# Hybrid layer: gated convolution, rotary windowed attention and expert-choice feed-forward experts

A Trainium2 kernel in raw Bass, and a series of changes to it. Each change is traced through the code, then its result is given.

The kernel takes 512 tokens of width 1024 through a gated convolution and rotary attention over dilated windows, and then through sixteen experts that each pick 64 tokens. Every engine runs its own program, and counting semaphores order them; a `step` helper makes the vector and GPSIMD engines wait for their own instruction where the next one needs it. The sync engine streams weights through a ring of 16 slots. The experts run in eight trips of a pair loop: the vector engine builds `picks` and `gated`, the tensor engine gathers tokens into banks 6 and 7, computes both experts through banks 0 to 5, and scatters results back through banks 6 and 7. The vector engine adds those results into `x_sb`, and a last normalisation writes the output.

## The inputs

The reference program's inputs, by name, type and shape:

~~~text
x: float32 [1, 512, 1024]
positions: int32 [1, 512]
g_mix: float32 [1, 1024]
w_in: float32 [1, 1024, 3072]
conv_w: float32 [1, 3, 512]
g_conv_out: float32 [1, 512]
g_attn_out: float32 [1, 512]
w_out: float32 [1, 1024, 1024]
g_ffn: float32 [1, 1024]
w_router: float32 [1, 1024, 16]
w_gate: float32 [1, 16, 1024, 2048]
w_up: float32 [1, 16, 1024, 2048]
w_down: float32 [1, 16, 2048, 1024]
g_final: float32 [1024]
~~~

## The kernel

This version passes the check below. Parts that the changes do not touch are left out, as marked.

~~~python
import math
from contextlib import ExitStack
import numpy as np
import concourse.bass as bass
from concourse import mybir
P = 128
F32 = mybir.dt.float32
I32 = mybir.dt.int32
ALU = mybir.AluOpType
ACT = mybir.ActivationFunctionType
AX = mybir.AxisListType
HEAD_DIM = 64
ROT_HALF = HEAD_DIM // 8
ROPE_THETA = 500000.0
RMS_EPS = 1e-6
MASKED = -1e30
CAPACITY_FACTOR = 2
PATTERNS = ((128, 1), (512, 4), (2048, 16))
def turn_parts(bits, count):
    left, parts = 2.0 * math.pi, []
    for _ in range(count):
        unit = 2.0 ** (math.floor(math.log2(left)) + 1 - bits)
        parts.append(math.floor(left / unit) * unit)
        left -= parts[-1]
    return (*parts, left)
TURN_PARTS = turn_parts(10, 3)
ROUND = 12582912.0
PI_INSIDE = 3.1415925
def hybrid_layer(nc, x_d, positions_d, g_mix_d, w_in_d, conv_w_d, g_conv_d, g_attn_d, w_out_d,
                 g_ffn_d, w_router_d, w_gate_d, w_up_d, w_down_d, g_final_d, out_d):
    _, S, D = x_d.shape
    _, E, _, F = w_gate_d.shape
    W = D // 2
    NT = S // P
    KD = D // P
    KW = W // P
    NH = W // HEAD_DIM
    CAP = CAPACITY_FACTOR * S // E
    B = 512
    ROUNDS = F // (2 * B)
    PAIRS = E // 2
    TAPS = conv_w_d.shape[1]
    assert S == B and D == 2 * B and CAP == 64 and NH == 2 * KW and TAPS == 3
    RING = 16
    SLOT = 2048
    FRONT_SLOTS = 16
    ROUND_SLOTS = 2 * (D // 256)
    EXPERT_SLOTS = ROUNDS * ROUND_SLOTS + F // 256
    PAIR_SLOTS = 2 * EXPERT_SLOTS
    assert PAIR_SLOTS % RING == 0 and FRONT_SLOTS == RING
    W_IN_COLUMNS = (W, 2 * W, 0, W + 256, 2 * W + 256, 256,
                    5 * W, 5 * W + 256, 3 * W, 3 * W + 256, 4 * W, 4 * W + 256)
    UNITS = KW * NT
    with ExitStack() as es:
        def sb(name, shape, dt=F32):
            return es.enter_context(nc.sbuf_tensor(name, shape, dt))
        def sem(name):
            return es.enter_context(nc.semaphore(name))
        ring = sb("ring", [P, RING, SLOT])
# ... lines 60 to 80 left out
        ZW = S + 2
# ... lines 82 to 118 left out
        bank = es.enter_context(nc.psum_tensor("bank", [P, 8, B], F32))
# ... lines 120 to 142 left out
        sin_ready = sem("sin_ready")
        kT_zeroed = sem("kT_zeroed")
        conv_done = sem("conv_done")
        c_copied = sem("c_copied")
# ... lines 147 to 152 left out
        qk_copied = sem("qk_copied")
        rope_done = sem("rope_done")
        qk_turned = sem("qk_turned")
        qT_ready = sem("qT_ready")
# ... lines 157 to 183 left out
        gated_ready = sem("gated_ready")
        gathered = sem("gathered")
        gated_turned = sem("gated_turned")
        putT_ready = sem("putT_ready")
        xeT_ready = sem("xeT_ready")
        silu_ready = sem("silu_ready")
        hid_ready = sem("hid_ready")
        hid_turned = sem("hid_turned")
        hidT_ready = sem("hidT_ready")
        y_ready = sem("y_ready")
        put_done = sem("put_done")
        x_added = sem("x_added")
        final_ready = sem("final_ready")
        def load_front_slot(eng, n):
            if n < 12:
                col = W_IN_COLUMNS[n]
                src = w_in_d[0, :, col:col + 256].rearrange("(k p) c -> p k c", p=P)
                dst = ring[:, n, :].rearrange("p (k c) -> p k c", k=KD)
            else:
                row = 256 * (n - 12)
                src = w_out_d[0, row:row + 256, :].rearrange("(k p) c -> p k c", p=P)
                dst = ring[:, n, :].rearrange("p (k c) -> p k c", k=2)
            eng.dma_start(dst, src).then_inc(slot_loaded[n], 16)
        def expert_slot_source(e, i):
            if i < ROUNDS * ROUND_SLOTS:
                r, q = divmod(i, ROUND_SLOTS)
                w = (w_gate_d, w_up_d)[q % 2]
                row = 256 * (q // 2)
                src = w[0, e, row:row + 256, 1024 * r:1024 * r + 1024]
            else:
                row = 256 * (i - ROUNDS * ROUND_SLOTS)
                src = w_down_d[0, e, row:row + 256, :]
            return src.rearrange("(k p) c -> p k c", p=P)
        def slot_rows(i):
            return ring[:, i % RING, :].rearrange("p (k c) -> p k c", k=2)
        block = es.enter_context(nc.Block())
        @block.sync
        def _(sp):
            for t in range(NT):
                sp.dma_start(x_sb[:, t, :], x_d[0, P * t:P * t + P, :]).then_inc(x_loaded[t], 16)
            for n in range(FRONT_SLOTS):
                load_front_slot(sp, n)
            with sp.Fori(0, PAIRS) as pair:
                for i in range(PAIR_SLOTS):
                    sp.wait_ge(slots_used, pair * PAIR_SLOTS + (i + 1))
                    dst = slot_rows(i)
                    src = expert_slot_source(pair * 2 + i // EXPERT_SLOTS, i % EXPERT_SLOTS)
                    sp.dma_start(dst, src).then_inc(slot_loaded[i % RING], 16)
            for t in range(NT):
                sp.wait_ge(final_ready, t + 1)
                sp.dma_start(out_d[0, P * t:P * t + P, :], h2[:, t, :]).then_inc(out_stored, 16)
            sp.wait_ge(out_stored, 16 * NT)
        @block.gpsimd
        def _(pool):
            steps = [0]
            def step(ins):
                steps[0] += 1
                ins.then_inc(pool_step, 1)
                pool.wait_ge(pool_step, steps[0])
            step(pool.memset(ident[:, :], 0.0))
            pool.affine_select(out=ident[:, :], in_=ident[:, :], compare_op=ALU.not_equal, fill=1.0,
                               base=0, pattern=[[-1, P]], channel_multiplier=1).then_inc(consts_ready, 1)
            pool.memset(ones[:, :], 1.0).then_inc(consts_ready, 1)
            freqs = np.float32(ROPE_THETA) ** (-np.arange(ROT_HALF, dtype=np.float32) / np.float32(ROT_HALF))
            for i in range(ROT_HALF):
                pool.memset(inv_freq[:, i:i + 1], float(freqs[i])).then_inc(consts_ready, 1)
            pool.iota(dist.bitcast(I32), pattern=[[-1, 2 * S - P]], base=S - P,
                      channel_multiplier=1).then_inc(consts_ready, 1)
            pool.iota(slot_ids[:, :], pattern=[[1, CAP]], base=1, channel_multiplier=0,
                      allow_small_or_imprecise_dtypes=True).then_inc(consts_ready, 1)
            pool.wait_ge(xn_turned, 2 * NT)
            pool.wait_ge(strip_ready, 1)
            pool.memset(kT[64:128, 0], 0.0).then_inc(kT_zeroed, 1)
            pool.memset(kT[0:64, 1], 0.0).then_inc(kT_zeroed, 1)
            pool.wait_ge(kT_zeroed, 2)
            for m in range(KW):
                pool.wait_ge(y_conv_ready, m + 1)
                dst = conv_sq if m == 0 else conv_sq1
                step(pool.tensor_tensor(dst, yT_conv[:, m, :], yT_conv[:, m, :], ALU.mult))
                if m:
                    step(pool.tensor_tensor(conv_sq, conv_sq, conv_sq1, ALU.add))
            pool.sem_inc(conv_sq_ready, 1)
            pool.wait_ge(scores_done, 2 * UNITS)
            for m in range(KW):
                pool.wait_ge(y_attn_ready, NT * (m + 1))
                dst = attn_sq if m == 0 else attn_sq1
                step(pool.tensor_tensor(dst, yT_attn[:, m, :], yT_attn[:, m, :], ALU.mult))
                if m:
                    step(pool.tensor_tensor(attn_sq, attn_sq, attn_sq1, ALU.add))
            pool.sem_inc(attn_sq_ready, 1)
        @block.scalar
        def _(act):
            act.dma_start(g_mix, g_mix_d[0].partition_broadcast(P)).then_inc(g_mix_loaded, 16)
            act.dma_start(gain_rows[0:12, :], conv_w_d[0].rearrange("w (c p) -> (w c) p", p=P)).then_inc(rows_loaded, 16)
            act.dma_start(gain_rows[12:16, :], g_conv_d[0].rearrange("(c p) -> c p", p=P)).then_inc(rows_loaded, 16)
            act.dma_start(gain_rows[16:20, :], g_attn_d[0].rearrange("(c p) -> c p", p=P)).then_inc(rows_loaded, 16)
            act.dma_start(pos_int.bitcast(I32), positions_d[0].rearrange("(t p) -> t p", p=P)).then_inc(rows_loaded, 16)
            act.dma_start(router[:, :].rearrange("p (k e) -> p k e", k=KD),
                          w_router_d[0].rearrange("(k p) e -> p k e", p=P)).then_inc(router_loaded, 16)
            roots = [0]
            def root(width):
                n = roots[0]
                roots[0] += 1
                act.wait_ge(var_ready, n + 1)
                act.activation(norm[:, n, 1, 0:width], norm[:, n, 0, 0:width], ACT.Sqrt).then_inc(root_ready, 1)
            def turned_half(t):
                act.wait_ge(xn_turned, 2 * t + 1)
                act.activation(hT[:, 0:4, P * t:P * t + P],
                               bank[:, 2 * t, :].rearrange("p (k s) -> p k s", k=4), ACT.Copy).then_inc(hT_ready, 1)
# ... lines 293 to 300 left out
            for m in range(KW):
# ... lines 302 to 305 left out
                if m == 0:
                    act.wait_ge(turns_ready, 1)
                    act.activation(sin_cos[:, :], reduced[:, :], ACT.Sin).then_inc(sin_ready, 1)
            def qT_copy(t):
                act.wait_ge(qk_turned, 2 * t + 1)
                act.activation(qT[:, :, P * t:P * t + P],
                               bank[:, 6, :].rearrange("p (m s) -> p m s", m=KW), ACT.Copy).then_inc(qT_ready, 1)
# ... lines 313 to 354 left out
            with act.Fori(0, PAIRS) as pair:
                act.wait_ge(gathered, pair * 2 + 1)
                act.activation(xeT[:, 0:4, :], bank[:, 6, :].rearrange("p (k s) -> p k s", k=4),
                               ACT.Copy).then_inc(xeT_ready, 1)
                for j in range(2):
# ... lines 360 to 365 left out
                    for r in range(ROUNDS):
                        act.wait_ge(hid_turned, pair * 4 + (2 * j + r + 1))
                        dst = hidT[:, 8 * r:8 * r + 8, :].rearrange("p (c b) s -> p b c s", c=2)
                        src = bank[:, 5, :].rearrange("p (b c s) -> p b c s", b=4, c=2)
                        act.activation(dst, src, ACT.Copy).then_inc(hidT_ready, 1)
                    act.wait_ge(slots_used, pair * PAIR_SLOTS + (FRONT_SLOTS + EXPERT_SLOTS * (j + 1)))
                    act.activation(y_pair[CAP * j:CAP * j + CAP, 0:512], bank[0:64, 4, :],
                                   ACT.Copy).then_inc(y_ready, 1)
            for t in range(NT):
                act.wait_ge(x_added, 2 * NT * (PAIRS - 1) + 2 * t + 2)
                act.activation(h2[:, t, :], x_sb[:, t, :], ACT.Square,
                               accum_out=sums[:, 2 * NT + t:2 * NT + t + 1]).then_inc(squared, 1)
                root(1)
        @block.vector
        def _(dve):
            steps = [0]
            norms = [0]
            def step(ins):
                steps[0] += 1
                ins.then_inc(dve_step, 1)
                dve.wait_ge(dve_step, steps[0])
            def inverse_root(total, count, width):
                n = norms[0]
                norms[0] += 1
                var, rt, inv, tmp = (norm[:, n, i, 0:width] for i in range(4))
                dve.tensor_scalar(var, total, 1.0 / count, RMS_EPS, ALU.mult, ALU.add).then_inc(var_ready, 1)
                dve.wait_ge(root_ready, n + 1)
                step(dve.reciprocal(inv, rt))
                step(dve.tensor_tensor(tmp, inv, inv, ALU.mult))
                step(dve.tensor_tensor(tmp, tmp, var, ALU.mult))
                step(dve.tensor_scalar(tmp, tmp, -0.5, 1.5, ALU.mult, ALU.add))
                step(dve.tensor_tensor(inv, inv, tmp, ALU.mult))
                return inv
            dve.wait_ge(rows_loaded, 64)
            dve.tensor_copy(pos_rows, pos_int.bitcast(I32)).then_inc(pos_ready, 1)
            dve.wait_ge(rows_turned, 2)
            dve.tensor_copy(columns[:, :], bank[:, 7, 0:24]).then_inc(columns_ready, 1)
            def turned_half(t):
                dve.wait_ge(xn_turned, 2 * t + 2)
                dve.tensor_copy(hT[:, 4:8, P * t:P * t + P],
                                bank[:, 2 * t + 1, :].rearrange("p (k s) -> p k s", k=4)).then_inc(hT_ready, 1)
# ... lines 407 to 421 left out
            for i in range(2):
                step(dve.tensor_scalar(turns[:, half * i:half * i + half], angles[:, :],
                                       1.0 / (2.0 * math.pi), 0.25 * i, ALU.mult, ALU.add))
            step(dve.tensor_scalar(turns[:, :], turns[:, :], ROUND, None, ALU.add))
            step(dve.tensor_scalar(turns[:, :], turns[:, :], ROUND, None, ALU.subtract))
            for i in range(2):
                dst = reduced[:, half * i:half * i + half]
                src = angles[:, :]
                for part in TURN_PARTS:
                    step(dve.scalar_tensor_tensor(out=dst, in0=turns[:, half * i:half * i + half], scalar=-part,
                                                  in1=src, op0=ALU.mult, op1=ALU.add))
                    src = dst
            step(dve.tensor_scalar(reduced[:, half:2 * half], reduced[:, half:2 * half], math.pi / 2, None, ALU.add))
            dve.tensor_scalar(reduced[:, :], reduced[:, :], PI_INSIDE, -PI_INSIDE,
                              ALU.min, ALU.max).then_inc(turns_ready, 1)
# ... lines 437 to 440 left out
            for (window, dil), far in list(zip(PATTERNS, reach))[1:]:
# ... lines 442 to 445 left out
                step(dve.tensor_tensor(strip[:, :], strip[:, :], mask_a, ALU.add))
            step(dve.tensor_scalar(mask_a, strip[:, :], 2.0, math.log(2.0), ALU.is_equal, ALU.mult))
            step(dve.tensor_scalar(mask_b, strip[:, :], 3.0, math.log(3.0), ALU.is_equal, ALU.mult))
            step(dve.tensor_tensor(mask_a, mask_a, mask_b, ALU.add))
            step(dve.tensor_scalar(strip[:, :], strip[:, :], 0.0, MASKED, ALU.is_equal, ALU.mult))
# ... lines 451 to 454 left out
            for m in range(KW):
                base = 3 * (m % 2)
                z = z_buf[m % 2]
                y = yT_conv[:, m, :]
                tap = [columns[:, KW * i + m:KW * i + m + 1] for i in range(TAPS)]
                dve.wait_ge(c_copied, m + 1)
                dve.wait_ge(conv_done, 3 * m + 2)
                step(dve.tensor_tensor(z[:, 1:S + 1], c_buf[m % 2], bank[:, base + 1, :], ALU.mult))
                step(dve.tensor_scalar(y, z[:, 0:S], tap[0], None, ALU.mult))
                step(dve.scalar_tensor_tensor(out=y, in0=z[:, 1:S + 1], scalar=tap[1], in1=y,
                                              op0=ALU.mult, op1=ALU.add))
                step(dve.scalar_tensor_tensor(out=y, in0=z[:, 2:S + 2], scalar=tap[2], in1=y,
                                              op0=ALU.mult, op1=ALU.add))
                dve.wait_ge(conv_done, 3 * m + 3)
                dve.tensor_tensor(y, y, bank[:, base + 2, :], ALU.mult).then_inc(y_conv_ready, 1)
            def kT_copy(t):
                dve.wait_ge(qk_turned, 2 * t + 2)
                if t == 0:
                    dve.wait_ge(kT_zeroed, 2)
                for h in range(2):
                    rows = slice(HEAD_DIM * h, HEAD_DIM * h + HEAD_DIM)
                    dve.tensor_copy(kT[rows, h, :, P * t:P * t + P],
                                    bank[rows, 7, :].rearrange("p (m s) -> p m s", m=KW)).then_inc(kT_ready, 1)
            for t in range(NT):
                base = 3 * (t % 2)
                dve.wait_ge(qkv_done, 3 * t + 1)
                dve.tensor_copy(v_sb[:, t, :], bank[:, base, :]).then_inc(v_copied, 1)
                if t == 0:
                    dve.wait_ge(conv_sums_done, NT)
                    inv_conv = inverse_root(bank[:, 6, 0:NT], W, NT)
                    dve.wait_ge(sin_ready, 1)
                heads = qk_stage[t % 2].rearrange("p (h c) -> p h c", c=HEAD_DIM)
                first, second = heads[:, :, 0:ROT_HALF], heads[:, :, ROT_HALF:2 * ROT_HALF]
                sin, cos = (sin_cos[:, half * i + ROT_HALF * t:half * i + ROT_HALF * t + ROT_HALF]
                            .unsqueeze(1).to_broadcast([P, 2 * NH, ROT_HALF]) for i in range(2))
                dve.wait_ge(qk_copied, 2 * t + 2)
                if t:
                    dve.wait_ge(rope_done, 2 * t)
                step(dve.tensor_tensor(rot[:, 0], first, cos, ALU.mult))
                step(dve.tensor_tensor(rot[:, 1], second, sin, ALU.mult))
                step(dve.tensor_tensor(rot[:, 2], second, cos, ALU.mult))
                step(dve.tensor_tensor(rot[:, 3], first, sin, ALU.mult))
                dve.tensor_tensor(first, rot[:, 0], rot[:, 1], ALU.subtract).then_inc(rope_done, 1)
                dve.tensor_tensor(second, rot[:, 2], rot[:, 3], ALU.add).then_inc(rope_done, 1)
                if t:
                    kT_copy(t - 1)
            kT_copy(NT - 1)
            dve.wait_ge(conv_sq_ready, 1)
            for m in range(KW):
                dve.tensor_scalar(yT_conv[:, m, :], yT_conv[:, m, :], columns[:, 12 + m:13 + m], None,
                                  ALU.mult).then_inc(y_conv_scaled, 1)
            def take_y(u):
                m, t = divmod(u, NT)
                dve.wait_ge(pv_done, u + 1)
                dve.tensor_copy(yT_attn[:, m, P * t:P * t + P], bank[:, 6 + u % 2, 0:P]).then_inc(y_attn_ready, 1)
            for i in range(UNITS + 1):
                if i < UNITS:
                    t = i % NT
                    seen = strip[:, S - P - P * t:2 * S - P - P * t]
                    for h in range(2):
                        c = 2 * i + h
                        dve.wait_ge(scores_done, c + 1)
                        dve.tensor_tensor_reduce(out=scores[i % 4][:, h, :], in0=bank[:, 2 * (i % 2) + h, :],
                                                 in1=seen, scale=1.0, scalar=-3e38, op0=ALU.add, op1=ALU.max,
                                                 accum_out=row_max[:, c:c + 1]).then_inc(max_ready, 1)
                    dve.wait_ge(max_ready, 2 * i + 2)
                    dve.tensor_scalar(neg_max[:, 2 * i:2 * i + 2], row_max[:, 2 * i:2 * i + 2], -1.0, None,
                                      ALU.mult).then_inc(neg_ready, 1)
                if i >= 1:
                    u = i - 1
                    dve.wait_ge(exp_done, 2 * u + 2)
# ... lines 526 to 534 left out
            take_y(UNITS - 1)
            def add_mix(o, inv):
                t, n = divmod(o % (2 * NT), 2)
                xs = x_sb[:, t, B * n:B * n + B]
                dve.wait_ge(mix_done, o + 1)
                if o >= 2 * NT:
                    dve.wait_ge(mix_added, o - 2 * NT + 1)
                dve.scalar_tensor_tensor(out=xs, in0=bank[:, o % 3, :], scalar=inv[:, t:t + 1], in1=xs,
                                         op0=ALU.mult, op1=ALU.add).then_inc(mix_added, 1)
# ... lines 544 to 556 left out
                add_mix(2 * NT + 2 * t, inv_attn)
                add_mix(2 * NT + 2 * t + 1, inv_attn)
                dve.wait_ge(squared, NT + t + 1)
                inv = inverse_root(sums[:, NT + t:NT + t + 1], D, 1)
                dve.scalar_tensor_tensor(out=h2[:, t, :], in0=x_sb[:, t, :], scalar=inv, in1=g_ffn,
                                         op0=ALU.mult, op1=ALU.mult).then_inc(h2_ready, 1)
            logits = bank[:, 3, 0:NT * E].rearrange("p (t e) -> p t e", t=NT)
            dve.wait_ge(logits_done, NT)
            step(dve.tensor_reduce(small[:, 0, :], logits, AX.X, ALU.max))
            dve.tensor_tensor(aff[:, :, :], logits, small[:, 0, :].unsqueeze(2).to_broadcast([P, NT, E]),
                              ALU.subtract).then_inc(shifted_ready, 1)
            dve.wait_ge(aff_exp, 1)
            step(dve.tensor_reduce(small[:, 1, :], aff[:, :, :], AX.X, ALU.add))
            step(dve.reciprocal(small[:, 2, :], small[:, 1, :]))
            dve.tensor_tensor(aff[:, :, :], aff[:, :, :], small[:, 2, :].unsqueeze(2).to_broadcast([P, NT, E]),
                              ALU.mult).then_inc(aff_ready, 1)
            dve.wait_ge(aff_turned, NT)
            step(dve.tensor_copy(top_row[0], bank[0:E, 4, :]))
            for i in range(CAP // 8):
                step(dve.max(top8[:, :], top_row[i % 2]))
                step(dve.match_replace(out=top_row[(i + 1) % 2], in_to_replace=top8[:, :],
                                       in_values=top_row[i % 2], imm_value=-1.0))
            taken, other, chosen = top_row[(CAP // 8) % 2], top_row[(CAP // 8 + 1) % 2], top_row[2]
            step(dve.tensor_scalar(chosen, taken, -1.0, None, ALU.is_equal))
            step(dve.memset(other, 1.0))
            step(dve.tensor_tensor_scan(taken, other, chosen, 0.0, ALU.mult, ALU.add))
            dve.tensor_tensor(other, taken, chosen, ALU.mult).then_inc(slot_row_ready, 1)
            dve.wait_ge(slot_row_turned, NT)
            step(dve.tensor_copy(slot_of[:, :, :], bank[:, 5, 0:NT * E].rearrange("p (t e) -> p t e", t=NT)))
            dve.sem_inc(hid_ready, 2)
            with dve.Fori(0, PAIRS) as pair:
                places = slot_of[:, :, bass.ds(pair * 2, 2)]
                gates = aff[:, :, bass.ds(pair * 2, 2)]
                dve.wait_ge(gathered, pair * 2)
                dve.wait_ge(gated_turned, pair)
                dve.tensor_tensor(picks, slot_ids[:, :].unsqueeze(1).unsqueeze(1).to_broadcast([P, NT, 2, CAP]),
                                  places.unsqueeze(3).to_broadcast([P, NT, 2, CAP]),
                                  ALU.is_equal).then_inc(picks_ready, 1)
                dve.wait_ge(picks_ready, pair + 1)
                dve.tensor_tensor(gated, picks, gates.unsqueeze(3).to_broadcast([P, NT, 2, CAP]),
                                  ALU.mult).then_inc(gated_ready, 1)
                dve.wait_ge(gathered, pair * 2 + 2)
                dve.tensor_copy(xeT[:, 4:8, :], bank[:, 7, :].rearrange("p (k s) -> p k s", k=4)).then_inc(xeT_ready, 1)
                dve.wait_ge(gated_turned, pair + 1)
                dve.tensor_copy(putT, bank[:, 5, :]).then_inc(putT_ready, 1)
                for j in range(2):
                    for r in range(ROUNDS):
                        dve.wait_ge(silu_ready, pair * 4 + (2 * j + r + 1))
                        dve.tensor_tensor(hid[r], silu[r], bank[:, 2 + r, :], ALU.mult).then_inc(hid_ready, 1)
                    dve.wait_ge(slots_used, pair * PAIR_SLOTS + (FRONT_SLOTS + EXPERT_SLOTS * (j + 1)))
                    dve.tensor_copy(y_pair[CAP * j:CAP * j + CAP, 512:1024], bank[64:128, 4, :]).then_inc(y_ready, 1)
                for o in range(2 * NT):
                    t, n = divmod(o, 2)
                    xs = x_sb[:, t, B * n:B * n + B]
                    dve.wait_ge(put_done, pair * (2 * NT) + (o + 1))
                    dve.tensor_tensor(xs, xs, bank[:, 6 + n, :], ALU.add).then_inc(x_added, 1)
            for t in range(NT):
                dve.wait_ge(squared, 2 * NT + t + 1)
                inv = inverse_root(sums[:, 2 * NT + t:2 * NT + t + 1], D, 1)
                dve.scalar_tensor_tensor(out=h2[:, t, :], in0=x_sb[:, t, :], scalar=inv, in1=g_final,
                                         op0=ALU.mult, op1=ALU.mult).then_inc(final_ready, 1)
        @block.tensor
        def _(pe):
            pe.wait_ge(consts_ready, 2)
            pe.wait_ge(rows_loaded, 64)
            pe.transpose(bank[:, 7, 0:20], gain_rows, ident[0:20, 0:20]).then_inc(rows_turned, 1)
            pe.wait_ge(pos_ready, 1)
            pe.transpose(bank[:, 7, 20:24], pos_rows, ident[0:NT, 0:NT]).then_inc(rows_turned, 1)
            for t in range(NT):
                pe.wait_ge(xn_ready, t + 1)
                if t == NT - 1:
                    pe.wait_ge(columns_ready, 1)
                for k in range(KD):
# ... lines 630 to 634 left out
            for m in range(KW):
                if m >= 2:
                    pe.wait_ge(y_conv_ready, m - 1)
                for i in range(3):
# ... lines 639 to 646 left out
                    mm.then_inc(conv_done, 1)
            def qk_turn(t):
                pe.wait_ge(rope_done, 2 * t + 2)
                if t == 0:
                    pe.wait_ge(var_ready, NT + 1)
# ... lines 652 to 686 left out
            qk_turn(NT - 1)
            def unit_scores(u):
                m, t = divmod(u, NT)
                if u >= 2:
                    pe.wait_ge(max_ready, 2 * u - 2)
                for h in range(2):
                    pe.matmul(bank[:, 2 * (u % 2) + h, :], qT[:, m, P * t:P * t + P], kT[:, h, m, :],
                              start=True, stop=True).then_inc(scores_done, 1)
# ... lines 695 to 700 left out
            for u in range(UNITS):
# ... lines 702 to 722 left out
                mm.then_inc(pv_done, 1)
            def mix_group(o):
                g, (t, n) = o // (2 * NT), divmod(o % (2 * NT), 2)
                yT = (yT_conv, yT_attn)[g]
# ... lines 727 to 737 left out
                mm.then_inc(mix_done, 1)
            def h2_turn_and_route(t):
                pe.wait_ge(h2_ready, t + 1)
                if t >= 2:
# ... lines 742 to 749 left out
                pe.wait_ge(h2T_ready, t + 1)
                for k in range(KD):
                    mm = pe.matmul(bank[:, 3, E * t:E * t + E], h2T[t % 2][:, P * k:P * k + P],
                                   router[:, E * k:E * k + E], start=(k == 0), stop=(k == KD - 1))
                mm.then_inc(logits_done, 1)
            pe.wait_ge(max_ready, 2 * UNITS)
            pe.wait_ge(y_conv_scaled, KW)
            for o in range(2 * NT):
                mix_group(o)
                if o == 2:
                    pe.wait_ge(attn_sq_ready, 1)
                    for s in range(NT):
                        pe.matmul(bank[:, 3, 256 + s:257 + s], attn_sq[:, P * s:P * s + P], ones[:, :],
                                  start=True, stop=True).then_inc(attn_sums_done, 1)
            pe.wait_ge(y_attn_scaled, KW)
            pe.wait_ge(router_loaded, 16)
            pe.wait_ge(y_attn_ready, UNITS)
            for t in range(NT):
                mix_group(2 * NT + 2 * t)
                mix_group(2 * NT + 2 * t + 1)
                if t:
                    h2_turn_and_route(t - 1)
            h2_turn_and_route(NT - 1)
            pe.wait_ge(aff_ready, 1)
            for t in range(NT):
                pe.transpose(bank[0:E, 4, P * t:P * t + P], aff[:, t, :], ident[:, :]).then_inc(aff_turned, 1)
            pe.wait_ge(slot_row_ready, 1)
            place_row = top_row[(CAP // 8 + 1) % 2]
            for t in range(NT):
                pe.transpose(bank[:, 5, E * t:E * t + E], place_row[:, P * t:P * t + P],
                             ident[0:E, 0:E]).then_inc(slot_row_turned, 1)
            with pe.Fori(0, PAIRS) as pair:
                pe.wait_ge(picks_ready, pair + 1)
                pe.wait_ge(x_added, pair * (2 * NT))
                for k in range(KD):
                    for t in range(NT):
                        mm = pe.matmul(bank[:, 6 + k // 4, P * (k % 4):P * (k % 4) + P],
                                       h2[:, t, P * k:P * k + P], picks[:, t, :, :].rearrange("p j s -> p (j s)"),
                                       start=(t == 0), stop=(t == NT - 1))
                    if k % 4 == 3:
                        mm.then_inc(gathered, 1)
                pe.wait_ge(gated_ready, pair + 1)
                pe.wait_ge(hidT_ready, pair * 4)
                for t in range(NT):
                    mm = pe.transpose(bank[:, 5, P * t:P * t + P],
                                      gated[:, t, :, :].rearrange("p j s -> p (j s)"), ident[:, :])
                mm.then_inc(gated_turned, 1)
                pe.wait_ge(xeT_ready, pair * 2 + 2)
                for j in range(2):
                    tokens = slice(CAP * j, CAP * j + CAP)
                    for r in range(ROUNDS):
                        pe.wait_ge(hid_ready, pair * 4 + (2 * j + r + 1))
                        for q in range(ROUND_SLOTS):
                            i = EXPERT_SLOTS * j + ROUND_SLOTS * r + q
                            pe.wait_ge(slot_loaded[i % RING], pair * (16 * PAIR_SLOTS // RING) + 16 * (i // RING + 2))
                            for kk in range(2):
                                k = 2 * (q // 2) + kk
                                for c in range(2):
                                    mm = pe.matmul(bank[64 * c:64 * c + 64, 2 * (q % 2) + r, :], xeT[:, k, tokens],
                                                   slot_rows(i)[:, kk, B * c:B * c + B],
                                                   start=(k == 0), stop=(k == KD - 1))
                            mm.then_inc(slots_used, 1)
                    for r in range(ROUNDS):
                        pe.wait_ge(hid_ready, pair * 4 + (2 * j + r + 3))
                        if r == 0 and j == 0:
                            pe.wait_ge(putT_ready, pair + 1)
                        else:
                            pe.wait_ge(hidT_ready, pair * 4 + (2 * j + r))
                        for b in range(4):
                            mm = pe.transpose(bank[:, 5, P * b:P * b + P], hid[r][:, P * b:P * b + P], ident[:, :])
                        mm.then_inc(hid_turned, 1)
                    pe.wait_ge(y_ready, pair * 4 + 2 * j)
                    pe.wait_ge(hidT_ready, pair * 4 + (2 * j + 2))
                    for q in range(F // 256):
                        i = EXPERT_SLOTS * j + ROUNDS * ROUND_SLOTS + q
                        pe.wait_ge(slot_loaded[i % RING], pair * (16 * PAIR_SLOTS // RING) + 16 * (i // RING + 2))
                        for kk in range(2):
                            f = 2 * q + kk
                            for c in range(2):
                                mm = pe.matmul(bank[64 * c:64 * c + 64, 4, :], hidT[:, f, :],
                                               slot_rows(i)[:, kk, B * c:B * c + B],
                                               start=(f == 0), stop=(f == F // P - 1))
                        mm.then_inc(slots_used, 1)
                pe.wait_ge(y_ready, pair * 4 + 4)
                for o in range(2 * NT):
                    t, n = divmod(o, 2)
                    if o >= 2:
                        pe.wait_ge(x_added, pair * (2 * NT) + (o - 1))
                    pe.matmul(bank[:, 6 + n, :], putT[:, P * t:P * t + P], y_pair[:, B * n:B * n + B],
                              start=True, stop=True).then_inc(put_done, 1)
_INS = ["x", "positions", "g_mix", "w_in", "conv_w", "g_conv_out", "g_attn_out", "w_out", "g_ffn", "w_router",
        "w_gate", "w_up", "w_down", "g_final"]
def kernel(**inputs):
    import concourse.bacc as bacc
    from concourse.bass_utils import run_bass_kernel_spmd
    nc = bacc.Bacc("TRN2", target_bir_lowering=False, num_devices=1)
    arrays, args = {}, []
    for name in _INS:
        a = np.ascontiguousarray(inputs[name])
        arrays[f"in_{name}"] = a
        args.append(nc.dram_tensor(f"in_{name}", a.shape, mybir.dt.from_np(a.dtype), kind="ExternalInput").ap())
    out = nc.dram_tensor("out_0", inputs["x"].shape, F32, kind="ExternalOutput").ap()
    hybrid_layer(nc, *args, out)
    r = run_bass_kernel_spmd(nc, [arrays], core_ids=[0])
    return r.results[0]["out_0"]
~~~

## The check

Each version is built for the chip and then run in the instruction-level simulator with its race detector on. The run must end, and the outputs must be finite and agree with the reference within bounds. A version can fail by a data race (a PSUM bank conflict among them), a semaphore race, a deadlock, NaN or inf, wrong values, a read of memory that it has not written, or a refusal by the build. The simulator fills memory that was never written with NaN and refuses most reads of bytes that still belong to an earlier tile.

## Change 1, to the kernel above

~~~diff
--- before.py
+++ after.py
@@ -587,8 +587,6 @@
             with dve.Fori(0, PAIRS) as pair:
                 places = slot_of[:, :, bass.ds(pair * 2, 2)]
                 gates = aff[:, :, bass.ds(pair * 2, 2)]
-                dve.wait_ge(gathered, pair * 2)
-                dve.wait_ge(gated_turned, pair)
                 dve.tensor_tensor(picks, slot_ids[:, :].unsqueeze(1).unsqueeze(1).to_broadcast([P, NT, 2, CAP]),
                                   places.unsqueeze(3).to_broadcast([P, NT, 2, CAP]),
                                   ALU.is_equal).then_inc(picks_ready, 1)
@@ -789,7 +787,6 @@
                     if k % 4 == 3:
                         mm.then_inc(gathered, 1)
                 pe.wait_ge(gated_ready, pair + 1)
-                pe.wait_ge(hidT_ready, pair * 4)
                 for t in range(NT):
                     mm = pe.transpose(bank[:, 5, P * t:P * t + P],
                                       gated[:, t, :, :].rearrange("p j s -> p (j s)"), ident[:, :])
@@ -818,7 +815,8 @@
                         for b in range(4):
                             mm = pe.transpose(bank[:, 5, P * b:P * b + P], hid[r][:, P * b:P * b + P], ident[:, :])
                         mm.then_inc(hid_turned, 1)
-                    pe.wait_ge(y_ready, pair * 4 + 2 * j)
+                    if j:
+                        pe.wait_ge(y_ready, pair * 4 + 2)
                     pe.wait_ge(hidT_ready, pair * 4 + (2 * j + 2))
                     for q in range(F // 256):
                         i = EXPERT_SLOTS * j + ROUNDS * ROUND_SLOTS + q
@@ -837,6 +835,7 @@
                         pe.wait_ge(x_added, pair * (2 * NT) + (o - 1))
                     pe.matmul(bank[:, 6 + n, :], putT[:, P * t:P * t + P], y_pair[:, B * n:B * n + B],
                               start=True, stop=True).then_inc(put_done, 1)
+                pe.wait_ge(x_added, (pair + 1) * (2 * NT))
 _INS = ["x", "positions", "g_mix", "w_in", "conv_w", "g_conv_out", "g_attn_out", "w_out", "g_ffn", "w_router",
         "w_gate", "w_up", "w_down", "g_final"]
 def kernel(**inputs):
~~~

The change drops the `gathered` and `gated_turned` waits heading the vector engine's pair loop and the tensor engine's `hidT_ready` wait before the `gated` transposes, limits one `y_ready` wait to the second expert, and adds a closing `x_added` wait. Two things are to be checked: whether `picks` and `gated` are fully read before their next rewrite, and whether banks 4 and 5 are copied out before the next pair's writes.

In each trip the tensor engine reads `picks` in 32 gather matmuls and counts `gathered` at k = 3 and k = 7. The vector engine reads `picks` itself for the product into `gated`, whose `gated_ready` releases the transposes; the last transpose counts `gated_turned`. The Trainium skill's TensorE page says matmuls finish in program order, so these counts cover every earlier read. Later in the same trip the vector engine passes `dve.wait_ge(gathered, pair * 2 + 2)` and `dve.wait_ge(gated_turned, pair + 1)`. Those are the very numbers the deleted waits asked for one trip on, so both buffers are free by then.

Bank 5 last holds the `hid` transposes. At j = 1, `pe.wait_ge(hidT_ready, pair * 4 + (2 * j + 2))` demands 4·pair + 4, which is the deleted target of the next trip. Bank 4 is copied out four times a trip, and `pe.wait_ge(y_ready, pair * 4 + 4)` precedes the put matmuls; j = 1 keeps its own wait. In trip 0 the removed targets were zero. The closing wait needs eight additions, fed by eight `put_done` counts already issued.

Verdict: it passes the check.

Result: the version passed the check.

## Change 2, on top of change 1

~~~diff
--- before.py
+++ after.py
@@ -255,7 +255,6 @@
             pool.wait_ge(strip_ready, 1)
             pool.memset(kT[64:128, 0], 0.0).then_inc(kT_zeroed, 1)
             pool.memset(kT[0:64, 1], 0.0).then_inc(kT_zeroed, 1)
-            pool.wait_ge(kT_zeroed, 2)
             for m in range(KW):
                 pool.wait_ge(y_conv_ready, m + 1)
                 dst = conv_sq if m == 0 else conv_sq1
@@ -591,6 +590,7 @@
                                   places.unsqueeze(3).to_broadcast([P, NT, 2, CAP]),
                                   ALU.is_equal).then_inc(picks_ready, 1)
                 dve.wait_ge(picks_ready, pair + 1)
+                dve.wait_ge(gated_turned, pair)
                 dve.tensor_tensor(gated, picks, gates.unsqueeze(3).to_broadcast([P, NT, 2, CAP]),
                                   ALU.mult).then_inc(gated_ready, 1)
                 dve.wait_ge(gathered, pair * 2 + 2)
@@ -778,7 +778,6 @@
                              ident[0:E, 0:E]).then_inc(slot_row_turned, 1)
             with pe.Fori(0, PAIRS) as pair:
                 pe.wait_ge(picks_ready, pair + 1)
-                pe.wait_ge(x_added, pair * (2 * NT))
                 for k in range(KD):
                     for t in range(NT):
                         mm = pe.matmul(bank[:, 6 + k // 4, P * (k % 4):P * (k % 4) + P],
@@ -787,6 +786,7 @@
                     if k % 4 == 3:
                         mm.then_inc(gathered, 1)
                 pe.wait_ge(gated_ready, pair + 1)
+                pe.wait_ge(hidT_ready, pair * 4)
                 for t in range(NT):
                     mm = pe.transpose(bank[:, 5, P * t:P * t + P],
                                       gated[:, t, :, :].rearrange("p j s -> p (j s)"), ident[:, :])
~~~

The change drops Pool's own wait on `kT_zeroed` and the tensor engine's `x_added` wait at the head of the pair loop, and puts back a `gated_turned` wait before the `gated` write and a `hidT_ready` wait before its transposes. Two things are to be checked: whether both `kT` memsets are ordered before every later access to those bytes, and whether the additions from banks 6 and 7 finish before the next gather overwrites them.

`pool.memset(kT[64:128, 0], 0.0)` covers 64 partitions from 64 on, and the second memset covers 0 to 63. The vector engine's `kT_copy(0)` stands behind `dve.wait_ge(kT_zeroed, 2)`, so its writes follow both. Pool's own next instruction is the 128-partition product into `conv_sq`, behind `pool.wait_ge(y_conv_ready, m + 1)`. The vector engine sends that count from its convolution loop, after `c_copied` and `conv_done` and ahead of `kT_copy`.

The Trainium skill's GPSIMD page says each Q7 core serves sixteen partitions of an instruction and starts the next one once its own share is done; consecutive Pool instructions are no barrier. The simulator counts the shares from an instruction's first partition, so the first memset's first share, partitions 64 to 79, belongs to core 0. The product gives 64 to 79 to core 4, which has no share in a 64-partition memset. Core 4 can therefore write in those partitions while core 0 still does, and the detector refuses two cores writing the same sixteen partitions at once, whichever bytes they write: a data race.

Banks 6 and 7 hold: `pe.wait_ge(x_added, (pair + 1) * (2 * NT))` ends each trip after all eight additions, ahead of the next gather.

Verdict: it fails with a data race.

Result: the version failed with a data race.

~~~text
RaceCondition: Serialization hazard (Pool instruction with Q7 core 0 writing SBUF partitions 64-79 then Pool instruction with Q7 core 4 writing SBUF partitions 64-79): the earlier instruction is Pool instruction #19 and engine Pool is only synchronized with Pool instructions through #18 when the current instruction issues; two Q7 cores both reading, or both writing, the same 16 SBUF partitions at the same time can corrupt data and hang the Pool engine (seen on trn2 hardware). Make the Pool engine wait for the earlier instruction's completion before it issues the current one.
Earlier instruction:
I-402 :  PL Memset wait:S[strip_ready]>=1 out=[dt.float32@r2_set+395264:[[6144, 64], [1, 2048]]] mode=Const constant=0  update:S[kT_zeroed]++1
Current instruction:
[cut]
~~~

## Change 3, to the kernel above

~~~diff
--- before.py
+++ after.py
@@ -16,14 +16,7 @@
 MASKED = -1e30
 CAPACITY_FACTOR = 2
 PATTERNS = ((128, 1), (512, 4), (2048, 16))
-def turn_parts(bits, count):
-    left, parts = 2.0 * math.pi, []
-    for _ in range(count):
-        unit = 2.0 ** (math.floor(math.log2(left)) + 1 - bits)
-        parts.append(math.floor(left / unit) * unit)
-        left -= parts[-1]
-    return (*parts, left)
-TURN_PARTS = turn_parts(10, 3)
+TURN_PARTS = (6.28125, 0.00193500518798828125, 3.0199049e-07)
 ROUND = 12582912.0
 PI_INSIDE = 3.1415925
 def hybrid_layer(nc, x_d, positions_d, g_mix_d, w_in_d, conv_w_d, g_conv_d, g_attn_d, w_out_d,
~~~

The change replaces the computed four-part split of two pi in `TURN_PARTS` with three literal constants, so each half of `reduced` takes three multiply-add steps instead of four. Two things are to be checked: whether the three constants add up to two pi closely enough for `sin_cos`, and whether the products of `turns` with them round little enough in float32 at the largest position.

6.28125 is 201/32 and 0.00193500518798828125 is 2029/2^20; their sum is 6.283185005187988. Two pi exceeds it by 3.019916e-07, and the third literal is 3.0199049e-07, about 1.1e-12 short. `turns` is a whole number after `ROUND` is added and subtracted, so the split costs 1.1e-12 a turn. Even a thousand turns give 1e-9, far below the float32 spacing near pi of 2.4e-7.

The Trainium skill's VectorE page gives float32 arithmetic, 24 significant bits. 201 takes 8 bits and 2029 takes 11, so their products with `turns` are exact below 2^16 and 2^13 turns. The largest `inv_freq` is 1, so 2^13 turns means a position near 51,000, against a sequence of 512 tokens. Past that the second product rounds by about 1.2e-10 a turn, and the third by far less.

`step` numbers its waits from `steps[0]`, so one fewer pass per half renumbers `dve_step` consistently. Each pass still completes before the next reads `dst`, and `turns_ready` still rises once.

Verdict: it passes the check.

Result: the version passed the check.

## Change 4, on top of change 3

~~~diff
--- before.py
+++ after.py
@@ -580,8 +580,6 @@
             with dve.Fori(0, PAIRS) as pair:
                 places = slot_of[:, :, bass.ds(pair * 2, 2)]
                 gates = aff[:, :, bass.ds(pair * 2, 2)]
-                dve.wait_ge(gathered, pair * 2)
-                dve.wait_ge(gated_turned, pair)
                 dve.tensor_tensor(picks, slot_ids[:, :].unsqueeze(1).unsqueeze(1).to_broadcast([P, NT, 2, CAP]),
                                   places.unsqueeze(3).to_broadcast([P, NT, 2, CAP]),
                                   ALU.is_equal).then_inc(picks_ready, 1)
@@ -773,7 +771,6 @@
                              ident[0:E, 0:E]).then_inc(slot_row_turned, 1)
             with pe.Fori(0, PAIRS) as pair:
                 pe.wait_ge(picks_ready, pair + 1)
-                pe.wait_ge(x_added, pair * (2 * NT))
                 for k in range(KD):
                     for t in range(NT):
                         mm = pe.matmul(bank[:, 6 + k // 4, P * (k % 4):P * (k % 4) + P],
@@ -782,7 +779,6 @@
                     if k % 4 == 3:
                         mm.then_inc(gathered, 1)
                 pe.wait_ge(gated_ready, pair + 1)
-                pe.wait_ge(hidT_ready, pair * 4)
                 for t in range(NT):
                     mm = pe.transpose(bank[:, 5, P * t:P * t + P],
                                       gated[:, t, :, :].rearrange("p j s -> p (j s)"), ident[:, :])
@@ -811,7 +807,8 @@
                         for b in range(4):
                             mm = pe.transpose(bank[:, 5, P * b:P * b + P], hid[r][:, P * b:P * b + P], ident[:, :])
                         mm.then_inc(hid_turned, 1)
-                    pe.wait_ge(y_ready, pair * 4 + 2 * j)
+                    if j:
+                        pe.wait_ge(y_ready, pair * 4 + 2)
                     pe.wait_ge(hidT_ready, pair * 4 + (2 * j + 2))
                     for q in range(F // 256):
                         i = EXPERT_SLOTS * j + ROUNDS * ROUND_SLOTS + q
@@ -830,6 +827,7 @@
                         pe.wait_ge(x_added, pair * (2 * NT) + (o - 1))
                     pe.matmul(bank[:, 6 + n, :], putT[:, P * t:P * t + P], y_pair[:, B * n:B * n + B],
                               start=True, stop=True).then_inc(put_done, 1)
+                pe.wait_ge(x_added, (pair + 1) * (2 * NT))
 _INS = ["x", "positions", "g_mix", "w_in", "conv_w", "g_conv_out", "g_attn_out", "w_out", "g_ffn", "w_router",
         "w_gate", "w_up", "w_down", "g_final"]
 def kernel(**inputs):
~~~

The change removes pair-loop waits on `gathered`, `gated_turned`, `x_added` and `hidT_ready`, restricts one `y_ready` wait to the second expert, and ends each tensor-engine iteration with an `x_added` wait. Two things are to be checked: whether the remaining waits order the reads of `picks` and `gated` before the next pair's writes, and whether banks 4 to 7 are read out before the next pair's matmuls and transposes reach them.

Two kinds of instruction read `picks`: the gather matmuls, which raise `gathered` by two a trip, and the vector product into `gated`. That product raises `gated_ready`, on which the transposes of `gated` wait before their last one raises `gated_turned`. Before copying `xeT` and `putT`, the vector engine waits for `gathered` at 2·pair + 2 and `gated_turned` at pair + 1. Entering trip p it has thus already seen 2p and p, which covers every reader of both buffers.

Bank 4 is emptied under `pe.wait_ge(y_ready, pair * 4 + 4)`, ahead of the put matmuls, and between experts under `pe.wait_ge(y_ready, pair * 4 + 2)`. Bank 5's last copies are counted by `hidT_ready`, awaited at 4·pair + 4 before the second expert's down matmuls. Banks 6 and 7 are released by the new last line, which asks for 8·(pair + 1) additions; the vector engine makes eight a trip, each needing only its `put_done`, so the wait ends. All removed targets were zero in trip 0, so nothing ahead of the loop loses an order.

Verdict: it passes the check.

Result: the version passed the check.

## Change 5, to the kernel above

~~~diff
--- before.py
+++ after.py
@@ -488,8 +488,6 @@
                 sin, cos = (sin_cos[:, half * i + ROT_HALF * t:half * i + ROT_HALF * t + ROT_HALF]
                             .unsqueeze(1).to_broadcast([P, 2 * NH, ROT_HALF]) for i in range(2))
                 dve.wait_ge(qk_copied, 2 * t + 2)
-                if t:
-                    dve.wait_ge(rope_done, 2 * t)
                 step(dve.tensor_tensor(rot[:, 0], first, cos, ALU.mult))
                 step(dve.tensor_tensor(rot[:, 1], second, sin, ALU.mult))
                 step(dve.tensor_tensor(rot[:, 2], second, cos, ALU.mult))
@@ -588,11 +586,11 @@
                 places = slot_of[:, :, bass.ds(pair * 2, 2)]
                 gates = aff[:, :, bass.ds(pair * 2, 2)]
                 dve.wait_ge(gathered, pair * 2)
-                dve.wait_ge(gated_turned, pair)
                 dve.tensor_tensor(picks, slot_ids[:, :].unsqueeze(1).unsqueeze(1).to_broadcast([P, NT, 2, CAP]),
                                   places.unsqueeze(3).to_broadcast([P, NT, 2, CAP]),
                                   ALU.is_equal).then_inc(picks_ready, 1)
                 dve.wait_ge(picks_ready, pair + 1)
+                dve.wait_ge(gated_turned, pair)
                 dve.tensor_tensor(gated, picks, gates.unsqueeze(3).to_broadcast([P, NT, 2, CAP]),
                                   ALU.mult).then_inc(gated_ready, 1)
                 dve.wait_ge(gathered, pair * 2 + 2)
~~~

The change deletes the vector engine's `rope_done` wait before the rotary products and moves its `gated_turned` wait from before the `picks` write to just before the `gated` write. Two things are to be checked: whether the previous tile's reads of `rot` are known complete when `rot` is rewritten, and whether the `picks` write is ordered after every earlier read of `picks` with only the `gathered` wait directly ahead of it.

`rot` is one buffer for all four tiles. In tile 0 the last product, into `rot[:, 3]`, goes through `step`, so the vector engine has waited for everything up to it. Next `dve.tensor_tensor(first, rot[:, 0], rot[:, 1], ALU.subtract)` reads `rot[:, 0]` and announces its end through `rope_done`. Tile 1 then passes `dve.wait_ge(qkv_done, 3 * t + 1)`, copies `v_sb`, passes `dve.wait_ge(qk_copied, 2 * t + 2)`, and rewrites `rot[:, 0]`. Those counts concern tile 1's own inputs, in bank 3 and `qk_stage[1]`, and do not report the subtraction. The rewrite is issued without the engine having waited for that read to complete, which the detector reports as a data race.

On the chip the vector queue is strict FIFO, and the addition and the `v_sb` copy stand in between, but the detector asks for a wait that covers the read's completion.

The `picks` write holds: `gathered` at 2·pair covers the matmuls, and the previous trip's `dve.wait_ge(gated_turned, pair + 1)` already followed the vector product that read `picks`.

Verdict: it fails with a data race.

Result: the version failed with a data race.

~~~text
RaceCondition: Single-core race (core 0)
WRITE(x_reg) without proper synchronization with prior op READ(x_reg) which is DVE instruction #100, but this WRITE is only synchronized with DVE instructions through #99.
Prior Instruction I-916 : DVE TensorTensor wait:S[dve_step]>=77 out=[dt.float32@x_reg_set:[[4096, 128], [64, 16], [1, 8]]] in=[dt.float32@x_reg_set+3072:[[4096, 128], [1, 128]], dt.float32@x_reg_set+3200:[[4096, 128], [1, 128]]] op=AluOpType.subtract  update:S[rope_done]++1
Current Instruction I-921 : DVE TensorTensor wait:S[qk_copied]>=4 out=[dt.float32@x_reg_set+3072:[[4096, 128], [1, 128]]] in=[dt.float32@x_reg_set+1024:[[4096, 128], [64, 16], [1, 8]], dt.float32@sin_cos_set+40:[[64, 128], [0, 16], [1, 8]]] op=AluOpType.mult  update:S[dve_step]++1
~~~
